# A change to a kernel

A Trainium2 kernel in raw Bass. Each change is traced through the code before it is run; then its result is given, and at the end why.

## The inputs

From the reference program:

~~~python
D_MODEL = 1024
BATCH = 1
SEQ = 512
DEPTH = 1
HEAD_DIM = 64
BLK = 128
A_GROUPS = ((128, 1), (512, 4), (2048, 16))
A_HEADS = 4
B_Q_HEADS = 8
B_KV_HEADS = 2
B_WINDOW = 128
C_HEADS = 4
N_BRANCH = 3
NUM_BUCKETS = 32
MAX_DISTANCE = max(w for w, _ in A_GROUPS)
D_FF = 4 * D_MODEL
CONV_WIDTH = 3
EPS = 1e-6
A_WIDTH = A_HEADS * HEAD_DIM
B_WIDTH = B_Q_HEADS * HEAD_DIM
C_WIDTH = C_HEADS * HEAD_DIM
B_GROUP = B_Q_HEADS // B_KV_HEADS
N_A_GROUP_HEADS = len(A_GROUPS) * A_HEADS
N_BIAS_HEADS = N_A_GROUP_HEADS + B_Q_HEADS
A_QKV_COLS = 3 * N_A_GROUP_HEADS * HEAD_DIM
B_Q_COLS = B_WIDTH
B_KV_COLS = 2 * B_KV_HEADS * HEAD_DIM
C_QKV_COLS = 3 * C_WIDTH
GATE_COLS = N_BRANCH * D_MODEL
OFF_B_Q = A_QKV_COLS
OFF_B_KV = OFF_B_Q + B_Q_COLS
OFF_C = OFF_B_KV + B_KV_COLS
OFF_GATE = OFF_C + C_QKV_COLS
IN_COLS = OFF_GATE + GATE_COLS
SCALE = HEAD_DIM ** -0.5
DEPTH_2 = 2
N_META = 16
CHUNK = 128
D_MIX = D_MODEL
RET_HEADS = 4
RET_DK = 128
RET_DV = 128
RET_THETA = 10000.0
def setup_inputs(seed=0):
    out = dict(first_inputs(seed))
    for name, value in second_inputs(seed + 1).items():
        if name != "x":
            out[name + "_2"] = value
    return out
def setup_inputs(seed=0):
    import zlib
    import numpy as np
    out = dict(_drawn_inputs(seed))
    spreads = {}
    factors = {'sinks': 4.407, 'diff_lambda_k1_2': 6.89, 'diff_lambda_k2_2': 8.0}
    for name, (base, spread) in spreads.items():
        noise = np.random.default_rng([zlib.crc32(name.encode()), seed]).standard_normal(out[name].shape)
        drawn = base * np.exp(spread * noise) if base else spread * noise
        out[name] = __import__('jax').numpy.asarray(drawn.astype(out[name].dtype))
    for name, factor in factors.items():
        out[name] = (out[name] * factor).astype(out[name].dtype)
    return out
~~~

## The kernel

This version passes the check below. Parts that the changes do not touch are left out, as marked.

~~~python
import math
from contextlib import ExitStack
import numpy as np
import concourse.bass as bass
from concourse import mybir
F32 = mybir.dt.float32
F32R = mybir.dt.float32r
ACT = mybir.ActivationFunctionType
ALU = mybir.AluOpType
AX = mybir.AxisListType
P = 128
DM = 1024
KT = DM // P
SEQ = 512
META = 16
T1, T2 = SEQ, SEQ + META
NBLK = SEQ // P
EPS = 1e-6
NEG = -1e30
HD = 64
SCALE = HD ** -0.5
# ... lines 22 to 29 left out
LAYERS = 2
FF2_TILES = 2816 // P
RQ, RK, DQ, DK, RV, DV, RG = 0, 4, 8, 12, 16, 20, 24
N_MIX = 28
# ... lines 34 to 73 left out
def program(nc, x_d, meta_d, stream_d, params_d, const1_d, const2_d, bias_lhs_d, bias_rhs_d, scratch, out_d):
    ctx = ExitStack()
    with ctx:
        def alloc(stack, name, shape, dt=F32):
            return stack.enter_context(nc.sbuf_tensor(name, shape, dt))
        def sem(name):
            return ctx.enter_context(nc.semaphore(name))
        xT = alloc(ctx, "xT", [P, KT, T2])
        h_hi = alloc(ctx, "h_hi", [P, KT, T2], F32R)
        h_lo = alloc(ctx, "h_lo", [P, KT, T2], F32R)
# ... lines 84 to 86 left out
        tmp = alloc(ctx, "tmp", [P, 4, T2])
# ... lines 88 to 91 left out
        stat = alloc(ctx, "stat", [P, 48])
# ... lines 93 to 99 left out
        neg_lam = alloc(ctx, "neg_lam", [P, LAYERS])
# ... lines 101 to 113 left out
        ident, ones, eps = par("ident"), par("ones"), par("eps")
# ... lines 115 to 145 left out
        def con2(name):
            a, n = CONST2[name]
            return const2[:, a:a + n]
# ... lines 149 to 154 left out
        with ExitStack() as s:
            f2_hi = alloc(s, "f2_hi", [P, FF2_TILES, T2], F32R)
            f2_lo = alloc(s, "f2_lo", [P, FF2_TILES, T2], F32R)
        with ExitStack() as s:
            yr_lo = alloc(s, "yr_lo", [P, RET_HEADS, T2], F32R)
            alloc(s, "mix_rk_dq", [P, DK - RK, T2])
            yd_lo = alloc(s, "yd_lo", [P, DIFF_HEADS, T2], F32R)
# ... lines 162 to 172 stand in the diff
            am = alloc(s, "am", [META, DIFF_HEADS, META])
# ... lines 174 to 180 stand in the diff
        ro_meta = alloc(ctx, "ro_meta", [META, 2, P])
        ro = tmp[:, 2:4, 0:SEQ]
        ps = ctx.enter_context(nc.psum_tensor("ps", [P, 8, 512], F32))
# ... lines 184 to 186 left out
        slot_free = [sem("slot_free0"), sem("slot_free1")]
# ... lines 188 to 194 left out
        x_new, h_hi_done, h_lo_done = sem("x_new"), sem("h_hi_done"), sem("h_lo_done")
# ... lines 196 to 212 left out
        half_a, px_free, swap_done, rope_done = sem("half_a"), sem("px_free"), sem("swap_done"), sem("rope_done")
        tanh_done, gate_done = sem("tanh_done"), sem("gate_done")
        dv_t, dv_read = sem("dv_t"), sem("dv_read")
        f_s, f_max, f_exp, f_a, f_t = sem("f_s"), sem("f_max"), sem("f_exp"), sem("f_a"), sem("f_t")
        f_read, f_o, od_read, m0_done = sem("f_read"), sem("f_o"), sem("od_read"), sem("m0_done")
        fm_s, fm_max, fm_exp, fm_a, fm_t = sem("fm_s"), sem("fm_max"), sem("fm_exp"), sem("fm_a"), sem("fm_t")
# ... lines 219 to 222 left out
        rt_done, rv_read, kd_done = sem("rt_done"), sem("rv_read"), sem("kd_done")
        sc_done, sd_done, st_done, state_done = sem("sc_done"), sem("sd_done"), sem("st_done"), sem("state_done")
        ro_done, bn_done, r_rstd_done, rn_done = sem("ro_done"), sem("bn_done"), sem("r_rstd_done"), sem("rn_done")
        rb_done, ry_done, rh_done, rl_done = sem("rb_done"), sem("ry_done"), sem("rh_done"), sem("rl_done")
# ... lines 227 to 235 left out
        def halves(ap, n):
            return ap.rearrange("p (a n) -> p a n", a=1 if n == T1 else 2)
        def bank(b, n):
            return ps[:, b:b + 1, 0:T1] if n == T1 else ps[:, b:b + 2, 0:T2 // 2]
# ... lines 240 to 315 left out
        HALF = T2 // 2
# ... lines 317 to 321 left out
        ND = len(diff_units)
        SLOT_P, SLOT_T = 4, 5
# ... lines 324 to 328 left out
        N_TB = 5
# ... lines 330 to 340 stand in the diff
        @block.sync
        def _(sp):
# ... lines 343 to 350 left out
            first = N_JOBS1 // 2
            for L in range(LAYERS):
# ... lines 353 to 358 left out
                first = u0 + N_MIX // 2
# ... lines 360 to 412 left out
        def _(act):
# ... lines 414 to 567 left out
            for part in range(2):
                u0 = U_FF1 + UNITS_FF1_HALF * part
                with act.Fori(0, FF1_HALF) as j:
                    jj = FF1_HALF * part + j
                    for s in range(2):
                        split_hi(*following(u0 // 2 + j, s))
                        act.wait_ge(slot_free[s], (G_FF1 + GROUPS_FF1_HALF * part) // 2 + j + 1)
                        nc.scalar.activation(cv[:, s, :], u_pad[:, s, 2:], ACT.Identity,
                                             scale=conv[:, at(jj + FF1_TILES * s), 2],
                                             bias=conv[:, at(jj + FF1_TILES * s), 3]).then_inc(tap_done, 1)
# ... lines 578 to 590 left out
            def ffn2(which, L):
                u0, g0, a0 = ffn2_base(which, L)
# ... lines 593 to 608 left out
            def mixer(L):
                u0, g0 = mix_base(L)
                def swap(p, part):
                    t = order[p]
                    ring = ringed.index(p)
                    cols, step = slice(HALF * part, HALF * (part + 1)), 32 if t >= DQ else 64
                    if p and not part:
                        act.wait_ge(half_a, (N_MIX - 1) * L + p)
# ... lines 617 to 629 left out
                def gate_tanh(p):
                    act.wait_ge(px_free, 2 * N_MIX * L + 2 * p + 2)
                    ring = ringed.index(p)
                    before = ringed[ring - 2]
                    act.wait_ge(rope_done, 32 * L + 2 * roped.index(before) + 2)
                    nc.scalar.activation(tmp[:, ring % 2, :], mix[:, order[p], :], ACT.Tanh, scale=0.5).then_inc(tanh_done, 1)
# ... lines 636 to 642 stand in the diff
                    act.wait_ge(f_max, ND * L + n + 1)
                    for m in range(2):
                        shift = stat[:, 8 + 4 * s + m:9 + 4 * s + m]
# ... lines 646 to 657 stand in the diff
                    h, b = diff_units[n]
# ... lines 659 to 665 stand in the diff
                    s = n % 2
# ... lines 667 to 674 stand in the diff
                    dst, src = yd_hi[:, h, 0:SEQ], ps[:, 5 if h == 3 else 2, :]
# ... lines 676 to 682 stand in the diff
                                         ACT.Copy).then_inc(fm_read, 1)
                def m_out():
                    act.wait_ge(fm_o, L + 1)
                    nc.scalar.activation(odm[:, :, :].rearrange("p a n -> p (a n)"), ps[0:META, 2, :], ACT.Copy)
                    for h in range(DIFF_HEADS):
                        last = nc.scalar.activation(sd[0:META, 0, h * P:(h + 1) * P], ps[0:META, 2, h * P:(h + 1) * P], ACT.Square,
                                                    scale=P ** -0.5, accum_out=m_small[:, 2, 4 + h:5 + h])
                    last.then_inc(odm_read, 1)
                def m_upper():
                    act.wait_ge(tb_done, N_TB * L + TB_AT["m"] + 1)
                    nc.scalar.activation(yd_hi[:, :, SEQ:T2], ps[:, 2, 0:DIFF_HEADS * META].rearrange("p (a n) -> p a n", n=META),
                                         ACT.Identity, scale=subw[:, L:L + 1]).then_inc(dh_done, 1)
# ... lines 695 to 701 stand in the diff
                def retention(p, point):
                    for h, stage in slot_r.get((p, point), []):
                        if stage == 1:
                            r_values(h)
                        if stage == 6:
                            r_upper(h)
                for p in range(N_MIX):
                    half, s = u0 + p // 2, p % 2
                    t, n_p, n_t = order[p], p - SLOT_P, p - SLOT_T
# ... lines 711 to 734 left out
                    if p == SLOT_TB3:
                        d_upper(3)
# ... lines 737 to 742 stand in the diff
                    for s in range(2):
                        split_hi(*following(u0 + i, s))
                        act.wait_ge(slot_free[s], g0 + i - N_MIX // 2 + 1)
                        h_upper(q, 2 * i + s - N_MIX, q + 2, T2)
                with act.Fori(N_MIX // 2, (N_MIX + KT) // 2) as i:
# ... lines 748 to 754 left out
        def _(dve):
# ... lines 756 to 977 left out
            for part in range(2):
                u0 = U_FF1 + UNITS_FF1_HALF * part
                g0 = G_FF1 + GROUPS_FF1_HALF * part
# ... lines 981 to 1001 left out
                with dve.Fori(0, KT // 2) as i:
                    for s in range(2):
# ... lines 1004 to 1008 left out
                        if part == 0:
                            V.tensor_copy(y, ps[:, 2 * s, :]).then_inc(slot_free[s], 1)
                        else:
                            V.tensor_tensor(y, y, ps[:, 2 * s, :], ALU.add).then_inc(slot_free[s], 1)
# ... lines 1013 to 1020 left out
            dve.wait_ge(const2_in, 16)
# ... lines 1022 to 1035 stand in the diff
                    split_lo(*following(u0 + j, 1))
                    dve.wait_ge(ah_done, a0 + j + 1)
                    V.tensor_tensor(tile(f2_lo, j, T2), tmp[:, 1, :], tile(f2_hi, j, T2).bitcast(F32), ALU.subtract
                                    ).then_inc(al_done, 1)
                V.memset(sumsq[:, :], 0.0)
                q = 3 + 3 * L + 2 * which
                with dve.Fori(0, KT // 2) as i:
                    for s in range(2):
                        for n in range(3):
                            c = 3 * s + n
# ... lines 1046 to 1052 stand in the diff
                dve.sem_inc(sumsq_done, 1)
                stat_inverse(q + 2, T2)
            def mixer(L):
                u0, g0 = mix_base(L)
                dmask = con2("dmask")
                decay = con2("decay").rearrange("p (h n) -> p h n", n=P)
                q_decay = con2("q_decay").rearrange("p (h n) -> p h n", n=P)
# ... lines 1060 to 1063 left out
                def evict(p, part):
                    t, cols = order[p], slice(HALF * part, HALF * (part + 1))
                    x, src = mix[:, t, cols], ps[:, px_banks(p)[part], 0:HALF]
                    if p in roped:
                        c, ring = 2 if t >= DQ else 0, ringed.index(p)
                        dve.wait_ge(swap_done, 32 * L + 2 * roped.index(p) + part + 1)
                        V.tensor_tensor(x, src, rope[:, c, cols], ALU.mult).then_inc(px_free, 1)
# ... lines 1071 to 1073 left out
                        V.tensor_tensor(x, x, swapped, ALU.add).then_inc(rope_done, 1)
                    else:
                        if p and not part:
                            dve.wait_ge(half_a, (N_MIX - 1) * L + p)
                        else:
                            dve.wait_ge(unit_done, 2 * u0 + p + 1)
                        V.tensor_tensor(x, src, rstd[:, cols], ALU.mult).then_inc(px_free, 1)
                def gate(p):
                    g = mix[:, order[p], :]
                    dve.wait_ge(tanh_done, 4 * L + order[p] - RG + 1)
                    V.scalar_tensor_tensor(g, tmp[:, ringed.index(p) % 2, :], 1.0, g, ALU.add, ALU.mult).then_inc(gate_done, 1)
                def d_max(n):
                    h, b = diff_units[n]
                    s, nk = n % 2, P * (b + 1)
                    dve.wait_ge(f_s, ND * L + n + 1)
                    end = META + nk if b < NBLK - 1 else nk
                    diag = ps[:, 3 * s:3 * s + 2, end - P:end]
# ... lines 1091 to 1122 stand in the diff
                    V.tensor_tensor(x, x, d_rstd[:, h % 2, :].unsqueeze(2).broadcast_to([P, NBLK, P]), ALU.mult
                                    ).then_inc(od_scaled, 1)
# ... lines 1125 to 1137 left out
                def m_norm():
                    dve.wait_ge(fm_exp, L + 1)
                    rec = m_small[:, 1, :]
# ... lines 1141 to 1148 left out
                    V.tensor_tensor(am[:, :, :], em[:, 0::2, :], em[:, 1::2, :], ALU.add).then_inc(fm_a, 1)
# ... lines 1150 to 1162 left out
                    return ap.unsqueeze(1).broadcast_to([P, NBLK, P])
                def r_keys(h):
# ... lines 1165 to 1171 stand in the diff
                    dve.wait_ge(sc_done, 4 * L + h + 1)
                    V.tensor_tensor(by_chunk(sd[:, s, :]), by_chunk(ps[:, b0, :]), each_chunk(decay[:, h, :]), ALU.mult)
                    V.tensor_tensor(sd_meta[:, s, :], ps[0:META, b0 + 2, 0:META], decay[0:META, h, 0:META], ALU.mult)
# ... lines 1175 to 1187 left out
                def r_stats(h):
                    s, b0 = h % 2, 3 * (h % 2)
                    dve.wait_ge(ro_done, 4 * L + h + 1)
# ... lines 1191 to 1205 left out
                def r_gated(h):
                    b0, w = 3 * (h % 2), gn_half[:, 4 * L + h:4 * L + h + 1]
                    dve.wait_ge(rb_done, 4 * L + h + 1)
                    dve.drain()
                    V.scalar_tensor_tensor(mix[:, RK + h, 0:SEQ], ps[:, b0 + 1, :], w, mix[:, RG + h, 0:SEQ], ALU.mult, ALU.mult)
                    V.scalar_tensor_tensor(mix[:, RK + h, SEQ:T2], ps[:, b0, 0:META], w, mix[:, RG + h, SEQ:T2], ALU.mult, ALU.mult
                                           ).then_inc(ry_done, 1)
                def r_lower(h):
                    dve.wait_ge(rh_done, 4 * L + h + 1)
                    V.tensor_tensor(yr_lo[:, h, :], mix[:, RK + h, :], yr_hi[:, h, :].bitcast(F32), ALU.subtract
                                    ).then_inc(rl_done, 1)
# ... lines 1217 to 1232 left out
                for p in range(N_MIX):
                    half, s = u0 + p // 2, p % 2
                    t, n_p, n_t = order[p], p - SLOT_P, p - SLOT_T
# ... lines 1236 to 1242 left out
                    if 0 <= n_p < ND:
                        d_max(n_p)
# ... lines 1245 to 1254 stand in the diff
                    if p - 1 in slot_tb or p - 1 == SLOT_TB3 - 1:
                        pass
# ... lines 1257 to 1264 left out
                    if 0 <= n_t < ND and n_t % 4 == 3:
# ... lines 1266 to 1274 stand in the diff
                q = 4 + 3 * L
                def out_pair(i):
                    for s in range(2):
# ... lines 1278 to 1284 stand in the diff
                dve.drain()
# ... lines 1286 to 1296 left out
        def _(pe):
            T = nc.tensor
            def unit(half, s, out, x_hi, x_lo, ks, n, start=True, stop=True, step=None):
                pe.wait_ge(lo_done, 2 * half + s + 1)
                for j, k in enumerate(ks):
                    if step is not None:
                        step(k)
                    for r, (w, x) in enumerate(((w_hi, x_hi), (w_hi, x_lo), (w_lo, x_hi))):
                        for p, c0, c1 in parts(n):
                            last = T.matmul(out[:, p, :], w[:, s, j * P:(j + 1) * P], x[:, k, c0:c1],
                                            start=start and j == 0 and r == 0,
                                            stop=stop and j == len(ks) - 1 and r == 2)
                last.then_inc(unit_done, 1)
# ... lines 1310 to 1316 left out
            def burst(q, r, n):
# ... lines 1318 to 1323 left out
                def step(k):
# ... lines 1325 to 1328 left out
            def streamed(q, r, n):
                def step(k):
                    if k == KT - 1:
                        sum_features(r, n)
                    pe.wait_ge(h_lo_done, KT * q + k + 1)
                return step
            step, rest = burst(0, 0, T1)
# ... lines 1336 to 1501 left out
            with pe.Fori(1, KT // 2) as i:
                for s in range(2):
                    pe.wait_ge(slot_free[s], G_OUT1 // 2 + i)
                    unit(U_OUT1 // 2 + i, s, bank(2 * s, T1), m_hi, m_lo, range(KT), T1)
            sum_features(1, T1)
            for part in range(2):
                half0 = (U_FF1 + UNITS_FF1_HALF * part) // 2
                slot0 = (G_FF1 + GROUPS_FF1_HALF * part) // 2
                def up_pair(j):
                    for s in range(2):
                        pe.wait_ge(slot_free[s], slot0 + j)
                        unit(half0 + j, s, bank(2 * s, T1), h_hi, h_lo, range(KT), T1)
                if part == 0:
                    step, rest = burst(1, 2, T1)
                    pe.wait_ge(slot_free[0], slot0)
                    unit(half0, 0, bank(0, T1), h_hi, h_lo, range(KT), T1, step=step)
                    rest()
                    pe.wait_ge(slot_free[1], slot0)
# ... lines 1520 to 1522 left out
                with pe.Fori(0, KT // 2) as i:
                    for s in range(2):
                        pe.wait_ge(slot_free[s], slot0 + FF1_HALF + i)
                        for n in range(2):
                            pe.wait_ge(al_done, FF1_HALF * part + KT * (n + 1))
# ... lines 1528 to 1548 stand in the diff
                    for s in range(2):
                        pe.wait_ge(slot_free[s], g0 + FF2_TILES + i)
# ... lines 1551 to 1557 stand in the diff
                def tile_ready(t):
                    p = where[t]
                    if p in roped:
                        pe.wait_ge(rope_done, 32 * L + 2 * roped.index(p) + 2)
                    else:
                        pe.wait_ge(px_free, 2 * N_MIX * L + 2 * p + 2)
                def unit_half(p, part):
                    s, half = p % 2, u0 + p // 2
                    if p >= 3:
                        pe.wait_ge(px_free, 2 * N_MIX * L + 2 * px_before(p) + part - 1)
# ... lines 1568 to 1574 left out
                def dv_transpose(h):
                    tile_ready(DV + h)
                    if h == 0:
                        pe.wait_ge(px_free, 2 * N_MIX * L + 6)
                    else:
                        pe.wait_ge(dv_read, 4 * L + h)
# ... lines 1581 to 1587 left out
                def d_products(n):
# ... lines 1589 to 1594 left out
                    else:
                        pe.wait_ge(px_free, 2 * N_MIX * L + 4 + 2 * n)
                    if b == NBLK - 1:
                        pe.wait_ge(dv_read, 4 * L + h + 1)
# ... lines 1599 to 1614 left out
                def d_transpose(n):
                    h, b = diff_units[n]
                    s = n % 2
# ... lines 1618 to 1625 stand in the diff
                    if b == 0:
                        pe.wait_ge(dv_read, 4 * L + h + 1)
                    pe.wait_ge(f_read, ND * L + n + 1)
# ... lines 1629 to 1631 left out
                    T.matmul(ps[:, 3 * s, 0:P], aT_meta[:, s, :], v_meta[:, 4 + h, :], start=False, stop=True).then_inc(f_o, 1)
                def d_back(h):
                    pe.wait_ge(od_scaled, 4 * L + h + 1)
                    pe.wait_ge(dv_read, 4 * L + min(h + 3, 4))
# ... lines 1636 to 1641 left out
                def m_products():
                    pe.wait_ge(dl_done, N_TB * L + TB_AT[1] + 1)
                    pe.wait_ge(dv_read, 4 * L + 4)
# ... lines 1645 to 1656 left out
                def m_transpose():
                    pe.wait_ge(fm_a, L + 1)
                    carry()
                    for h in range(DIFF_HEADS):
                        last = T.transpose(ps[0:META, 2, META * h:META * (h + 1)], am[:, h, :], ident[0:META, 0:META])
                    last.then_inc(fm_t, 1)
                def m_values():
# ... lines 1664 to 1670 stand in the diff
                    pe.wait_ge(dl_done, N_TB * L + TB_AT[2] + 1)
                    carry()
                    for h in range(DIFF_HEADS):
                        last = T.transpose(ps[:, 2, META * h:META * (h + 1)], odm[:, h, :], ident[0:META, 0:META])
                    last.then_inc(tb_done, 1)
                def r_transpose(h):
# ... lines 1677 to 1679 left out
                    if h < 2:
                        pe.wait_ge(od_read, ND * L + 15 + h)
# ... lines 1682 to 1690 left out
                    T.transpose(ps[0:META, b0 + 2, 0:P], mix[:, RV + h, SEQ:T2], ident).then_inc(rt_done, 1)
                def r_products(h):
                    s, b0 = h % 2, 3 * (h % 2)
                    tile_ready(RQ + h)
                    pe.wait_ge(rv_read, 4 * L + h + 1)
# ... lines 1696 to 1706 left out
                def r_values(h):
                    s, b0 = h % 2, 3 * (h % 2)
                    pe.wait_ge(sd_done, 4 * L + h + 1)
                    pe.wait_ge(state_done, 4 * L + h + 1)
                    for b in range(NBLK):
# ... lines 1712 to 1718 stand in the diff
                    for b in range(NBLK):
                        c = slice(b * P, (b + 1) * P)
                        T.transpose(ps[:, b0 + 1, c], ro[:, s, c], ident)
                    T.transpose(ps[:, b0, 0:META], ro_meta[:, s, :], ident[0:META, 0:META]).then_inc(rb_done, 1)
# ... lines 1723 to 1733 left out
                for p in range(N_MIX):
                    n_p, n_t = p - SLOT_P, p - SLOT_T
# ... lines 1736 to 1761 left out
                def out_part(i, s, ks, first=False, last_part=False):
                    pe.wait_ge(lo_done, 2 * (u0 + i) + s + 1)
                    for k in ks:
# ... lines 1765 to 1771 stand in the diff
                i0 = N_MIX // 2
# ... lines 1773 to 1798 stand in the diff
            sum_features(4 + 3 * LAYERS, T2)
def bucket(dist):
    exact = N_BUCKETS // 2
    nf = np.maximum(dist, 1).astype(np.float32)
    large = exact + (np.log(nf / np.float32(exact)) / np.float32(math.log(2048 / exact))
# ... lines 1804 to 1814 left out
def constants2():
    out = np.zeros((P, N_CONST2), np.float32)
    def put(name, a):
        c, n = CONST2[name]
        out[:a.shape[0], c:c + n] = a.reshape(a.shape[0], n)
# ... lines 1820 to 1823 left out
    put("cos_r", np.concatenate([np.cos(freq)] * 2))
    put("sin_r", np.concatenate([-np.sin(freq), np.sin(freq)]))
    inv = np.power(f(500000.0), -np.arange(0, 16, 2, dtype=f) / f(16)).astype(f)
    freq = (inv[:, None] * pos[None, :]).astype(f)
    cos, sin = np.ones((P, T2), f), np.zeros((P, T2), f)
    for m in range(2):
# ... lines 1830 to 1837 stand in the diff
    scale = P ** -0.5
    put("decay", np.stack([np.where(rel >= 0, np.exp(g * np.maximum(rel, 0)), 0.0) * scale for g in gamma], 1))
    put("q_decay", np.broadcast_to(np.exp(gamma[:, None] * (i + 1)), (P, RET_HEADS, P)))
    kd = np.exp(gamma[None, :] * (P - 1 - i)[:, None]) * scale
    put("k_decay", kd)
    put("k_decay_meta", kd[P - META:])
    put("dmask", np.where(i[None, :] > i[:, None], NEG, 0.0))
    return out
def kernel(**inp):
# ... lines 1847 to 1863 left out
    gate = tiles(w_in, off_gate + np.arange(3 * DM)).transpose(1, 0, 2, 3).reshape(3, KT, KT, P, P)
# ... lines 1865 to 1896 left out
    def put(name, v):
        c, n = PARAMS[name]
        params[:, c:c + n] = v.reshape(v.shape[0], n) if v.ndim > 1 else v
# ... lines 1900 to 1943 left out
~~~

## The check

Each version is built for the chip and then run in the instruction-level simulator with its race detector on. The run must end, and the outputs must be finite and agree with the reference within bounds. A version can fail by a data race, a semaphore race, a deadlock, NaN or inf, wrong values, a read of memory that it has not written, or a refusal by the build. The simulator fills memory that was never written with NaN and refuses most reads of bytes that still belong to an earlier tile. The race detector takes semaphore waits and drains, with what follows from them, as order. Queue order serves between TensorE's matmuls and transposes, except in the row-tile case below; on another engine it does not order a compute instruction's write after an earlier compute instruction's read, whatever the distance. It also counts as data races, when nothing orders them, two engines on one PSUM bank and 32-partition quadrant, reads included; two matmuls from different row tiles of one tiling mode into one bank and quadrant; and two Pool instructions in which different Q7 cores both read or both write the same 16 partitions, the cores being counted from each operand's start partition. A wait on an engine's compute instruction covers its earlier compute instructions. Most reads of SBUF or PSUM bytes last written under another tensor's name are refused, padding included.

## Change 1, to the kernel above

~~~diff
--- before.py
+++ after.py
@@ -162,11 +162,11 @@
             yr_hi = alloc(s, "yr_hi", [P, RET_HEADS, T2], F32R)
             yd_hi = alloc(s, "yd_hi", [P, DIFF_HEADS, T2], F32R)
         mix = alloc(ctx, "mix", [P, N_MIX, T2])
-        v_meta = alloc(ctx, "v_meta", [META, 8, P])
+        v_meta = alloc(ctx, "v_meta", [P, 8, P])
         rope = alloc(ctx, "rope", [P, 4, T2])
         e_prob = alloc(ctx, "e_prob", [P, 2, 2, T2])
         aT = alloc(ctx, "aT", [P, 2, SEQ])
-        aT_meta = alloc(ctx, "aT_meta", [META, 2, P])
+        aT_meta = alloc(ctx, "aT_meta", [P, 2, P])
         od = alloc(ctx, "od", [P, 2, NBLK, P])
         with ExitStack() as s:
             em = alloc(s, "em", [META, 2 * DIFF_HEADS, META])
@@ -174,7 +174,7 @@
             amT = alloc(s, "amT", [META, DIFF_HEADS, META])
             odm = alloc(s, "odm", [META, DIFF_HEADS, P])
         kd = alloc(ctx, "kd", [P, 2, 3, P])
-        kd_meta = alloc(ctx, "kd_meta", [META, 2, P])
+        kd_meta = alloc(ctx, "kd_meta", [P, 2, P])
         sd = alloc(ctx, "sd", [P, 2, SEQ])
         sd_meta = alloc(ctx, "sd_meta", [META, 2, META])
         state = alloc(ctx, "state", [P, 2, NBLK, P])
@@ -330,11 +330,13 @@
         slot_r = {(21, "a"): [(0, 1)], (22, "a"): [(0, 2)], (23, "a"): [(0, 4)], (24, "a"): [(0, 6)],
                   (22, "b"): [(1, 1)], (23, "b"): [(1, 2)], (24, "b"): [(1, 4)], (25, "b"): [(1, 6)],
                   (25, "a"): [(2, 1)], (26, "a"): [(2, 2)], (27, "a"): [(2, 4)],
-                  (26, "b"): [(3, 1)], (27, "b"): [(2, 6), (3, 2)]}
+                  (26, "b"): [(3, 1)], (27, "b"): [(3, 2)], "out": [(2, 6)]}
         def ffn2_base(which, L):
             return (U_B2 // 2 + UNITS_LAYER // 2 * L + which * (UNITS_FF2 + N_MIX + KT) // 2,
                     G_B2 // 2 + GROUPS_LAYER // 2 * L + which * (GROUPS_FF2 + KT) // 2,
                     FF1_TILES + FF2_TILES * (2 * L + which))
+        def ffn2_banks(which, L):
+            return (0, 2) if (which, L) == (0, 0) else (2, 0)
         def mix_base(L):
             return (U_B2 + UNITS_FF2) // 2 + UNITS_LAYER // 2 * L, (G_B2 + GROUPS_FF2) // 2 + GROUPS_LAYER // 2 * L
         block = ctx.enter_context(nc.Block())
@@ -636,7 +638,7 @@
                 def dv_copy(h):
                     act.wait_ge(dv_t, 4 * L + h + 1)
                     nc.scalar.activation(mix[:, DV + h, 0:SEQ], ps[:, 2, :], ACT.Copy)
-                    nc.scalar.activation(v_meta[:, 4 + h, :], ps[0:META, 5, 0:P], ACT.Copy).then_inc(dv_read, 1)
+                    nc.scalar.activation(v_meta[0:META, 4 + h, :], ps[0:META, 5, 0:P], ACT.Copy).then_inc(dv_read, 1)
                 def d_exps(n):
                     h, b = diff_units[n]
                     s, nk = n % 2, P * (b + 1)
@@ -646,12 +648,12 @@
                         total = stat[:, 16 + 4 * s + m:17 + 4 * s + m]
                         if b < NBLK - 1:
                             last = nc.scalar.activation(e_prob[:, s, m, 0:META + nk], ps[:, 3 * s + m, 0:META + nk], ACT.Exp,
-                                                        bias=shift, scale=SCALE, accum_out=total)
+                                                        bias=shift, accum_out=total)
                         else:
                             nc.scalar.activation(e_prob[:, s, m, META:T2], ps[:, 3 * s + m, :], ACT.Exp,
-                                                 bias=shift, scale=SCALE, accum_out=total)
+                                                 bias=shift, accum_out=total)
                             last = nc.scalar.activation(e_prob[:, s, m, 0:META], ps[:, 3 * s + 2, META * m:META * (m + 1)],
-                                                        ACT.Exp, bias=shift, scale=SCALE,
+                                                        ACT.Exp, bias=shift,
                                                         accum_out=stat[:, 18 + 4 * s + m:19 + 4 * s + m])
                     last.then_inc(f_exp, 1)
                 def d_copy(n):
@@ -659,7 +661,7 @@
                     s, nk = n % 2, P * (b + 1)
                     act.wait_ge(f_t, ND * L + n + 1)
                     nc.scalar.activation(aT[:, s, 0:nk], ps[:, 3 * s + 1, 0:nk], ACT.Copy)
-                    src = ps[0:META, 3 * s + 1, 3 * P:4 * P] if b < NBLK - 1 else ps[0:META, 3 * s + 2, 0:P]
+                    src = ps[:, 3 * s + 1, 3 * P:4 * P] if b < NBLK - 1 else ps[:, 3 * s + 2, 0:P]
                     nc.scalar.activation(aT_meta[:, s, :], src, ACT.Copy).then_inc(f_read, 1)
                 def d_out(n):
                     h, b = diff_units[n]
@@ -667,8 +669,8 @@
                     if h >= 2:
                         act.wait_ge(tb_done, N_TB * L + TB_AT[h - 2] + 1)
                     act.wait_ge(f_o, ND * L + n + 1)
-                    nc.scalar.activation(od[:, h % 2, b, :], ps[:, 3 * s, 0:P], ACT.Copy)
-                    nc.scalar.activation(state[:, s, 0, :], ps[:, 3 * s, 0:P], ACT.Square, scale=P ** -0.5,
+                    nc.scalar.activation(od[:, h % 2, b, :], ps[:, 3 * s, 0:P], ACT.Identity, scale=stat[:, 24 + 4 * s:25 + 4 * s])
+                    nc.scalar.activation(state[:, s, 0, :], ps[:, 3 * s, 0:P], ACT.Square, scale=stat[:, 40 + s:41 + s],
                                          accum_out=d_ssq[:, h % 2, b:b + 1]).then_inc(od_read, 1)
                 def d_upper(h):
                     act.wait_ge(tb_done, N_TB * L + TB_AT[h] + 1)
@@ -676,7 +678,7 @@
                     nc.scalar.activation(dst, src, ACT.Identity, scale=subw[:, L:L + 1]).then_inc(dh_done, 1)
                 def m_exps():
                     act.wait_ge(fm_max, L + 1)
-                    nc.scalar.activation(em[:, :, :], em[:, :, :], ACT.Exp, scale=SCALE).then_inc(fm_exp, 1)
+                    nc.scalar.activation(em[:, :, :], em[:, :, :], ACT.Exp).then_inc(fm_exp, 1)
                 def m_copy():
                     act.wait_ge(fm_t, L + 1)
                     nc.scalar.activation(amT[:, :, :].rearrange("p a n -> p (a n)"), ps[0:META, 2, 0:DIFF_HEADS * META],
@@ -695,7 +697,7 @@
                 def r_values(h):
                     act.wait_ge(rt_done, 4 * L + h + 1)
                     nc.scalar.activation(mix[:, RV + h, 0:SEQ], ps[:, 3 * (h % 2), :], ACT.Copy)
-                    nc.scalar.activation(v_meta[:, h, :], ps[0:META, 3 * (h % 2) + 2, 0:P], ACT.Copy).then_inc(rv_read, 1)
+                    nc.scalar.activation(v_meta[0:META, h, :], ps[0:META, 3 * (h % 2) + 2, 0:P], ACT.Copy).then_inc(rv_read, 1)
                 def r_upper(h):
                     act.wait_ge(ry_done, 4 * L + h + 1)
                     nc.scalar.activation(yr_hi[:, h, :], mix[:, RK + h, :], ACT.Copy).then_inc(rh_done, 1)
@@ -737,6 +739,7 @@
                     retention(p, "b")
                     if t >= RG:
                         gate_tanh(p)
+                r_upper(2)
                 r_upper(3)
                 q = 4 + 3 * L
                 def out_pair(i):
@@ -1022,14 +1025,15 @@
             stat_inverse(4, T2)
             def ffn2(which, L):
                 u0, g0, a0 = ffn2_base(which, L)
+                at_bank = ffn2_banks(which, L)
                 with dve.Fori(0, FF2_TILES) as j:
                     r = halves(rstd[:, :], T2)
                     dve.drain()
                     dve.wait_ge(unit_done, 2 * (u0 + j) + 1)
-                    V.tensor_tensor(halves(tmp[:, 0, :], T2), bank(0, T2), r, ALU.mult).then_inc(slot_free[0], 1)
+                    V.tensor_tensor(halves(tmp[:, 0, :], T2), bank(at_bank[0], T2), r, ALU.mult).then_inc(slot_free[0], 1)
                     split_lo(*following(u0 + j, 0))
                     dve.wait_ge(unit_done, 2 * (u0 + j) + 2)
-                    V.tensor_tensor(halves(tmp[:, 1, :], T2), bank(2, T2), r, ALU.mult).then_inc(slot_free[1], 1)
+                    V.tensor_tensor(halves(tmp[:, 1, :], T2), bank(at_bank[1], T2), r, ALU.mult).then_inc(slot_free[1], 1)
                     dve.drain()
                     dve.wait_ge(silu_done, a0 - FF1_TILES + j + 1)
                     V.tensor_tensor(tmp[:, 1, :], tmp[:, 1, :], tmp[:, 0, :], ALU.mult).then_inc(a_tmp, 1)
@@ -1046,7 +1050,7 @@
                             split_lo(*following(u0 + FF2_TILES + 3 * i + c // 2, c % 2))
                         dve.wait_ge(unit_done, 2 * (u0 + FF2_TILES) + 6 * i + 3 * s + 3)
                         x = tile(xT, 2 * i + s, T2)
-                        V.scalar_tensor_tensor(halves(x, T2), bank(2 * s, T2), 0.5, halves(x, T2), ALU.mult, ALU.add
+                        V.scalar_tensor_tensor(halves(x, T2), bank(at_bank[s], T2), 0.5, halves(x, T2), ALU.mult, ALU.add
                                                ).then_inc(slot_free[s], 1)
                         new_x(q, 2 * i + s, x)
                 dve.drain()
@@ -1091,32 +1095,31 @@
                     V.tensor_tensor(diag, diag, dmask.unsqueeze(1).broadcast_to([P, 2, P]), ALU.add)
                     dve.drain()
                     neg = stat[:, 8 + 4 * s:10 + 4 * s]
-                    V.tensor_reduce(neg, ps[:, 3 * s:3 * s + 2, 0:end], AX.X, ALU.max)
+                    last = V.tensor_reduce(neg, ps[:, 3 * s:3 * s + 2, 0:end], AX.X, ALU.max, negate=True)
                     if b == NBLK - 1:
                         main = stat[:, 32 + 4 * s:34 + 4 * s]
-                        V.tensor_reduce(main, ps[:, 3 * s + 2, 0:2 * META].rearrange("p (a n) -> p a n", n=META), AX.X, ALU.max)
+                        V.tensor_reduce(main, ps[:, 3 * s + 2, 0:2 * META].rearrange("p (a n) -> p a n", n=META), AX.X, ALU.max,
+                                        negate=True)
                         dve.drain()
-                        V.tensor_tensor(neg, neg, main, ALU.max)
-                    dve.drain()
-                    V.tensor_scalar(neg, neg, -SCALE, None, ALU.mult).then_inc(f_max, 1)
+                        last = V.tensor_tensor(neg, neg, main, ALU.min)
+                    last.then_inc(f_max, 1)
                 def d_norm(n):
                     h, b = diff_units[n]
                     s, nk = n % 2, P * (b + 1)
                     dve.wait_ge(f_exp, ND * L + n + 1)
-                    rec = stat[:, 24 + 4 * s:26 + 4 * s]
+                    rec, total = stat[:, 24 + 4 * s:26 + 4 * s], stat[:, 16 + 4 * s:18 + 4 * s]
                     if b == NBLK - 1:
-                        V.tensor_tensor(rec, stat[:, 16 + 4 * s:18 + 4 * s], stat[:, 18 + 4 * s:20 + 4 * s], ALU.add)
+                        V.tensor_tensor(total, total, stat[:, 18 + 4 * s:20 + 4 * s], ALU.add)
                         dve.drain()
-                        V.reciprocal(rec, rec)
-                    else:
-                        V.reciprocal(rec, stat[:, 16 + 4 * s:18 + 4 * s])
+                    V.reciprocal(rec, total)
                     dve.drain()
-                    V.tensor_tensor(rec[:, 1:2], rec[:, 1:2], neg_lam[:, L:L + 1], ALU.mult)
+                    V.tensor_scalar(stat[:, 40 + s:41 + s], rec[:, 0:1], P ** -0.5, None, ALU.mult)
+                    V.scalar_tensor_tensor(rec[:, 1:2], total[:, 0:1], neg_lam[:, L:L + 1], rec[:, 1:2], ALU.mult, ALU.mult)
                     dve.drain()
                     e0, e1 = e_prob[:, s, 0, 0:nk + META], e_prob[:, s, 1, 0:nk + META]
-                    V.tensor_scalar(e1, e1, rec[:, 1:2], None, ALU.mult)
-                    dve.drain()
-                    V.scalar_tensor_tensor(e0, e0, rec[:, 0:1], e1, ALU.mult, ALU.add).then_inc(f_a, 1)
+                    V.scalar_tensor_tensor(e0, e1, rec[:, 1:2], e0, ALU.mult, ALU.add).then_inc(f_a, 1)
+                V.memset(v_meta[:, :, :], 0.0)
+                V.memset(kd_meta[:, :, :], 0.0)
                 def d_scale(h):
                     dve.wait_ge(d_rstd_done, 4 * L + h + 1)
                     x = od[:, h % 2, :, :]
@@ -1165,7 +1168,7 @@
                     s, b1 = h % 2, 3 * (h % 2) + 1
                     dve.wait_ge(rt_done, 4 * L + h + 1)
                     V.tensor_scalar(kd[:, s, :, :], by_chunk(ps[:, b1, 0:3 * P]), con2("k_decay")[:, h:h + 1], None, ALU.mult)
-                    V.tensor_scalar(kd_meta[:, s, :], ps[0:META, b1, 3 * P:4 * P], con2("k_decay_meta")[0:META, h:h + 1], None,
+                    V.tensor_scalar(kd_meta[0:META, s, :], ps[0:META, b1, 3 * P:4 * P], con2("k_decay_meta")[0:META, h:h + 1], None,
                                     ALU.mult).then_inc(kd_done, 1)
                 def r_decay(h):
                     s, b0 = h % 2, 3 * (h % 2)
@@ -1245,10 +1248,10 @@
                     if p == SLOT_MP:
                         m_max()
                     retention(p, "a")
+                    if 0 <= n_p < ND:
+                        d_norm(n_p)
                     evict(p, 1)
                     retention_rest(p, "a")
-                    if 0 <= n_p < ND:
-                        d_norm(n_p)
                     if p == SLOT_MP:
                         m_norm()
                     split_lo(*following(half, s))
@@ -1266,9 +1269,11 @@
                         d_scale(n_t // 4)
                     if p and order[p - 1] >= RG:
                         gate(p - 1)
+                gate(N_MIX - 1)
+                r_gated(2)
                 r_stats(3)
                 r_norm(3)
-                gate(N_MIX - 1)
+                r_lower(2)
                 r_gated(3)
                 r_lower(3)
                 V.memset(sumsq[:, :], 0.0)
@@ -1278,7 +1283,7 @@
                         split_lo(*following(u0 + i, s))
                         dve.wait_ge(unit_done, 2 * (u0 + i) + s + 1)
                         x = tile(xT, 2 * i + s - N_MIX, T2)
-                        V.tensor_tensor(halves(x, T2), halves(x, T2), bank((0, 6)[s], T2), ALU.add).then_inc(slot_free[s], 1)
+                        V.tensor_tensor(halves(x, T2), halves(x, T2), bank((6, 0)[s], T2), ALU.add).then_inc(slot_free[s], 1)
                         new_x(q, 2 * i + s - N_MIX, x)
                 with dve.Fori(N_MIX // 2, (N_MIX + KT) // 2) as i:
                     out_pair(i)
@@ -1528,21 +1533,22 @@
                             unit(half0 + FF1_HALF + 2 * i + s, n, bank(2 * s, T1), f1_hi, f1_lo,
                                  range(KT * n, KT * (n + 1)), T1, start=n == 0, stop=n == 1)
             sum_features(3, T1)
-            def first_pair(u0, g0, step, rest=None):
+            def first_pair(u0, g0, at_bank, step, rest=None):
                 pe.wait_ge(slot_free[0], g0)
-                unit(u0, 0, bank(0, T2), h_hi, h_lo, range(KT), T2, step=step)
+                unit(u0, 0, bank(at_bank[0], T2), h_hi, h_lo, range(KT), T2, step=step)
                 if rest is not None:
                     rest()
                 pe.wait_ge(slot_free[1], g0)
-                unit(u0, 1, bank(2, T2), h_hi, h_lo, range(KT), T2)
+                unit(u0, 1, bank(at_bank[1], T2), h_hi, h_lo, range(KT), T2)
             def ffn2(which, L):
                 u0, g0, a0 = ffn2_base(which, L)
+                at_bank = ffn2_banks(which, L)
                 def up_pair(j):
                     for s in range(2):
                         pe.wait_ge(slot_free[s], g0 + j)
-                        unit(u0 + j, s, bank(2 * s, T2), h_hi, h_lo, range(KT), T2)
+                        unit(u0 + j, s, bank(at_bank[s], T2), h_hi, h_lo, range(KT), T2)
                 if which == 1:
-                    first_pair(u0, g0, streamed(4 + 3 * L, 6 + 3 * L, T2))
+                    first_pair(u0, g0, at_bank, streamed(4 + 3 * L, 6 + 3 * L, T2))
                 with pe.Fori(1, FF2_TILES) as j:
                     up_pair(j)
                 with pe.Fori(0, KT // 2) as i:
@@ -1551,7 +1557,7 @@
                         for n in range(3):
                             c, ks = 3 * s + n, range(KT * n, min(KT * (n + 1), FF2_TILES))
                             pe.wait_ge(al_done, a0 + ks[-1] + 1)
-                            unit(u0 + FF2_TILES + 3 * i + c // 2, c % 2, bank(2 * s, T2), f2_hi, f2_lo, ks, T2,
+                            unit(u0 + FF2_TILES + 3 * i + c // 2, c % 2, bank(at_bank[s], T2), f2_hi, f2_lo, ks, T2,
                                  start=n == 0, stop=n == 2)
             def mixer(L):
                 u0, g0 = mix_base(L)
@@ -1618,8 +1624,8 @@
                     pe.wait_ge(f_a, ND * L + n + 1)
                     for i in range(b + 1):
                         T.transpose(ps[:, 3 * s + 1, i * P:(i + 1) * P], e_prob[:, s, 0, META + i * P:META + (i + 1) * P], ident)
-                    dst = ps[0:META, 3 * s + 1, 3 * P:4 * P] if b < NBLK - 1 else ps[0:META, 3 * s + 2, 0:P]
-                    T.transpose(dst, e_prob[:, s, 0, 0:META], ident).then_inc(f_t, 1)
+                    dst = ps[:, 3 * s + 1, 3 * P:4 * P] if b < NBLK - 1 else ps[:, 3 * s + 2, 0:P]
+                    T.transpose(dst, e_prob[:, s, 0, 0:P], ident).then_inc(f_t, 1)
                 def d_values(n):
                     h, b = diff_units[n]
                     s = n % 2
@@ -1664,7 +1670,7 @@
                     pe.wait_ge(fm_read, L + 1)
                     carry()
                     for h in range(DIFF_HEADS):
-                        last = T.matmul(ps[0:META, 2, h * P:(h + 1) * P], amT[:, h, :], v_meta[:, 4 + h, :], start=True, stop=True)
+                        last = T.matmul(ps[0:META, 2, h * P:(h + 1) * P], amT[:, h, :], v_meta[0:META, 4 + h, :], start=True, stop=True)
                     last.then_inc(fm_o, 1)
                 def m_back():
                     pe.wait_ge(odm_scaled, L + 1)
@@ -1712,7 +1718,7 @@
                         c = slice(b * P, (b + 1) * P)
                         T.matmul(ps[:, b0 + 2, c], sd[:, s, c], mix[:, RV + h, c], start=True, stop=False)
                         T.matmul(ps[:, b0 + 2, c], mix[:, RQ + h, c], state[:, s, b, :], start=False, stop=True)
-                    T.matmul(ps[0:META, b0, 0:P], sd_meta[:, s, :], v_meta[:, h, :], start=True, stop=True).then_inc(ro_done, 1)
+                    T.matmul(ps[0:META, b0, 0:P], sd_meta[:, s, :], v_meta[0:META, h, :], start=True, stop=True).then_inc(ro_done, 1)
                 def r_back(h):
                     s, b0 = h % 2, 3 * (h % 2)
                     pe.wait_ge(rn_done, 4 * L + h + 1)
@@ -1765,7 +1771,7 @@
                         y_hi, y_lo = (yr_hi, yr_lo) if k < 4 else (yd_hi, yd_lo)
                         for r, (w, x) in enumerate(((w_hi, y_hi), (w_hi, y_lo), (w_lo, y_hi))):
                             for p, c0, c1 in parts(T2):
-                                last = T.matmul(bank((0, 6)[s], T2)[:, p, :], w[:, s, k * P:(k + 1) * P], x[:, k % 4, c0:c1],
+                                last = T.matmul(bank((6, 0)[s], T2)[:, p, :], w[:, s, k * P:(k + 1) * P], x[:, k % 4, c0:c1],
                                                 start=first and k == ks[0] and r == 0, stop=last_part and k == ks[-1] and r == 2)
                     if last_part:
                         last.then_inc(unit_done, 1)
@@ -1773,26 +1779,31 @@
                 for s in range(2):
                     pe.wait_ge(slot_free[s], g0)
                 pe.wait_ge(dl_done, N_TB * (L + 1))
+                pe.wait_ge(px_free, 2 * N_MIX * (L + 1))
+                out_part(i0, 0, range(4, 8), first=True)
+                r_back(2)
+                r_values(3)
                 pe.wait_ge(ry_done, 4 * L + 3)
-                out_part(i0, 0, range(4, 8), first=True)
-                r_values(3)
-                pe.wait_ge(px_free, 2 * N_MIX * (L + 1))
                 out_part(i0, 1, range(4, 8), first=True)
+                pe.wait_ge(rl_done, 4 * L + 2)
+                out_part(i0, 0, range(0, 2))
+                out_part(i0, 1, range(0, 2))
                 r_back(3)
                 pe.wait_ge(rl_done, 4 * L + 3)
-                out_part(i0, 0, range(0, 3))
+                out_part(i0, 0, range(2, 3))
+                out_part(i0, 1, range(2, 3))
                 pe.wait_ge(rl_done, 4 * L + 4)
                 out_part(i0, 0, range(3, 4), last_part=True)
-                out_part(i0, 1, range(0, 4), last_part=True)
+                out_part(i0, 1, range(3, 4), last_part=True)
                 with pe.Fori(i0 + 1, (N_MIX + KT) // 2) as i:
                     for s in range(2):
                         pe.wait_ge(slot_free[s], g0 + i - i0)
                         out_part(i, s, [4, 5, 6, 7, 0, 1, 2, 3], first=True, last_part=True)
             step, rest = burst(2, 4, T2)
-            first_pair(*ffn2_base(0, 0)[:2], step, rest)
+            first_pair(*ffn2_base(0, 0)[:2], ffn2_banks(0, 0), step, rest)
             for L in range(LAYERS):
                 if L:
-                    first_pair(*ffn2_base(0, L)[:2], streamed(2 + 3 * L, 4 + 3 * L, T2))
+                    first_pair(*ffn2_base(0, L)[:2], ffn2_banks(0, L), streamed(2 + 3 * L, 4 + 3 * L, T2))
                 ffn2(0, L)
                 mixer(L)
                 ffn2(1, L)
@@ -1830,8 +1841,9 @@
         for part, sign in ((0, -1), (1, 1)):
             rows = slice(HD * m + 32 * part, HD * m + 32 * part + 8)
             cos[rows], sin[rows] = np.cos(freq), sign * np.sin(freq)
-    put("cos_d", cos)
-    put("sin_d", sin)
+    root_scale = f(math.sqrt(SCALE))
+    put("cos_d", cos * root_scale)
+    put("sin_d", sin * root_scale)
     gamma = np.log(1.0 - 2.0 ** (-5.0 - np.arange(RET_HEADS)))
     i = np.arange(P)
     rel = i[None, :] - i[:, None]
~~~

### Trace

1. Inventory, in diff order.
 - `v_meta`, `aT_meta`, `kd_meta` go from 16 to 128 partitions.
 - `slot_r` moves (2,6) to key `"out"`. New `ffn2_banks`.
 - ACT writes `v_meta[0:META]`. The exps lose `scale=SCALE`. `d_copy` reads 128 partitions. `d_out` scales by `stat[24+4s]` and `stat[40+s]`. `r_upper(2)` moves to the tail.
 - DVE: `ffn2` banks; `d_max` negated; `d_norm` unnormalised; two memsets; `d_norm` before `evict(p, 1)`; reordered tail; out banks (6,0).
 - PE: `ffn2` banks; 128-column meta transpose; `[0:META]` slices; tail reordered.
 - Constants: `cos_d`, `sin_d` times sqrt(SCALE).

2. Space. The Bass allocator reserves a tile's bytes on all 128 partitions, so 16 to 128 partitions changes no offset. Overlay from the freed `f2` stack: `f2_hi` is 22·528·4 = 46464 B and `f2_lo` runs to 92928. `mix` takes 59136, `v_meta` 59136–63232, `rope` to 71680, `e_prob` to 80128, `aT` to 84224, `aT_meta` to 85248, `od` to 89344, `kd` to 92416, `kd_meta` to 93440. The inner stack `em`+`am`+`amT`+`odm` = 512+256+256+2048 = 3072 equals `kd`, so it does not touch `kd_meta`.

3. Are rows 16–127 of `v_meta` stale bytes of `f2_lo`? `V.memset(v_meta[:, :, :], 0.0)` stands in the body of `mixer(L)`, so it runs once per layer, after `ffn2(0, L)` rewrote those bytes. Before it, DVE waited for `unit_done` up to 2(u0+22)+6·3+3+3 = 2(u0+22)+24, all 24 down units, so PE's reads of `f2_lo` are over, and those followed `al_done` of DVE's writes. The later ACT write of `dv_copy` to rows 0–15 waits `dv_t`; `dv_transpose` waits `tile_ready`, an eviction that DVE issues after the memset. Ordered on both sides. `kd_meta` gets the same treatment, then DVE's own write in `r_keys`, far later and past drains.

4. Does the K=128 meta product in `d_values` stay right? Rows 16–127 of `aT_meta` hold transposed `e_prob` columns 16–127, finite weights; the matching `v_meta` rows are 0. At b=0 the written width is META+128 = 144, at least 128, so no unwritten column is read. The state product lines are left out; zeros on both sides serve either slicing.

5. PSUM of the transpose. b=0..2: main columns reach at most 3P, meta at 3P:4P, now all rows, all of which `d_copy` reads. b=3: bank 3s+2, columns 0:P. That bank already carried 128-row scores, read by `d_max` on all partitions and waited through `f_exp`, `f_a`. Retention's reuse waits `od_read` 15+h, later than ACT's copy.

6. Softmax algebra. a = (1/t0)(e0 + neg_lam·(t0/t1)·e1). The code gives `rec[1]` = total0·neg_lam·(1/t1), e0 = e1·rec1 + e0, then `od` = ps·rec0, and Square uses rec0·P^-0.5. Equal. Each read after write in `d_norm` has a drain: total, reciprocal, rec1. With b=3 the negated maxima combine by `ALU.min`, which is minus the maximum. The removed drain stood before the removed multiplication; `last` is the reduce or the min, which completes `neg`.

7. Scale. q (t ≥ DQ) and k both take the rope rows of `cos_d`/`sin_d`, so scores gain SCALE once; unrotated rows have cos = 1 times the root, sin 0. Main, meta and `em` exps all drop SCALE. `m_max` is left out.

8. New cross-engine reads: ACT `d_out(n)` reads `stat[24+4s]` and `stat[40+s]`; `d_norm(n+2)` overwrites them. SLOT_P=4 and SLOT_T=5 put `d_out(n)` at p=n+5 and `d_exps(n+2)` at p=n+6, and `d_norm(n+2)` waits `f_exp` of the latter, which covers the former. `total`, now also written by DVE, is rewritten by ACT only after `f_max` n+2, which follows `d_norm(n)`. The width 48 holds column 41; any other users of 40–41 would lie in left-out lines.

9. Can `d_norm(n_p)` before `evict(p, 1)` hang? It needs `d_exps(n_p)`, which waits `f_max`, already incremented. `swap`, which ACT may do earlier in the slot, needs PE units gated on `px_free` of earlier tiles, not `evict(p, 1)`. `gate_tanh(p)`, which does need it, closes ACT's slot. No cycle appears.

10. Mixer tail. PE: `px_free` complete, so banks 6–7 are free for `out_part(i0, 0)`. Then `r_back(2)` (needs `rn_done` 3, from the earlier slots) writes banks 0 and 1; `r_values(3)` banks 3 and 5; `ry_done` 3 before `out_part(i0, 1)` into 0–1. DVE: `gate(27)`, `r_gated(2)` (needs `rb_done` 3), `r_stats(3)` (needs `ro_done` 4, already behind `r_back(2)` on PE), `r_norm(3)`, `r_lower(2)` (needs ACT `r_upper(2)`, after `ry_done` 3), then head 3. PE takes `rl_done` 2, `r_back(3)`, then 3, 4. Every wait is met by something earlier in the chain. k runs 4–7, 0–1, 2, 3 for each s, with start only at k=4 and stop only at k=3. DVE evicts `(6, 0)[s]`, matching.

11. `ffn2_banks`: (0,0) follows FF1, which uses bank 2s, and keeps (0,2). `ffn2(1, L)` uses 2–3 for s=0, last used by heads 2 and 3 of retention and closed by `rl_done` 4; s=1 uses 0–1 behind `slot_free[1]`, whose last evictor read bank 0. `ffn2(0, 1)` inherits (2,0). The next mixer's p=0 banks are left out; later tiles follow its full stream over `h_lo_done`, hence the last eviction.

12. Name overlays: `r_lower(2)` puts `yr_lo[2]` over RQ+2 and `r_upper(2)` puts `yr_hi[2]` over RV+2, now later than before, and PE's `r_values(2)` has ended by then. The key `"out"` does not disturb `slot_r.get((p, point), [])`; other users are unseen.

13. Weighing: the riskiest new access is the 128-row read of `v_meta`, closed by the memset in each layer; next the `stat` reads in `d_out`, closed by `f_exp`. No printed line fails. The remaining doubt is in left-out lines: first mixer banks, stat columns. The forecast is a pass.

Verdict before the run: it passes the check (chance of passing: 79 in 100).

### Result

The version passed the check. It also gave the right result on a Trainium2 chip.

## Why change 1 passed

A near version failed with a data race:

~~~text
PsumBankConflict: PSUM bank conflict (core 0): DVE READ(ps) and the earlier PE WRITE(ps) both use PSUM bank 0, partitions 0-31, and nothing orders them: the earlier instruction is PE instruction #9763 and engine DVE is only synchronized with PE instructions through #9738.
Prior Instruction I-11824 :  PE Matmult wait:S[h_lo_done]>=37 out=[dt.float32@ps_set:[[4096, 128], [1, 264]]] in=[dt.float32r@h_hi_set+2112:[[4224, 128], [1, 264]], dt.float32r@w_hi_set+512:[[2048, 128], [1, 128]]] start_tensor_calc=False stop_tensor_calc=False tile_size=(128, 128) tile_position=(0, 0) 
[cut]
~~~

From that version to this one (the hunks that bear on the fault; 4 others are left out):

~~~diff
--- before.py
+++ after.py
@@ -336,4 +336,6 @@
                     G_B2 // 2 + GROUPS_LAYER // 2 * L + which * (GROUPS_FF2 + KT) // 2,
                     FF1_TILES + FF2_TILES * (2 * L + which))
+        def ffn2_banks(which, L):
+            return (0, 2) if (which, L) == (0, 0) else (2, 0)
         def mix_base(L):
             return (U_B2 + UNITS_FF2) // 2 + UNITS_LAYER // 2 * L, (G_B2 + GROUPS_FF2) // 2 + GROUPS_LAYER // 2 * L
@@ -1531,19 +1534,20 @@
                                  range(KT * n, KT * (n + 1)), T1, start=n == 0, stop=n == 1)
             sum_features(3, T1)
-            def first_pair(u0, g0, step, rest=None):
+            def first_pair(u0, g0, at_bank, step, rest=None):
                 pe.wait_ge(slot_free[0], g0)
-                unit(u0, 0, bank(0, T2), h_hi, h_lo, range(KT), T2, step=step)
+                unit(u0, 0, bank(at_bank[0], T2), h_hi, h_lo, range(KT), T2, step=step)
                 if rest is not None:
                     rest()
                 pe.wait_ge(slot_free[1], g0)
-                unit(u0, 1, bank(2, T2), h_hi, h_lo, range(KT), T2)
+                unit(u0, 1, bank(at_bank[1], T2), h_hi, h_lo, range(KT), T2)
             def ffn2(which, L):
                 u0, g0, a0 = ffn2_base(which, L)
+                at_bank = ffn2_banks(which, L)
                 def up_pair(j):
                     for s in range(2):
                         pe.wait_ge(slot_free[s], g0 + j)
-                        unit(u0 + j, s, bank(2 * s, T2), h_hi, h_lo, range(KT), T2)
+                        unit(u0 + j, s, bank(at_bank[s], T2), h_hi, h_lo, range(KT), T2)
                 if which == 1:
-                    first_pair(u0, g0, streamed(4 + 3 * L, 6 + 3 * L, T2))
+                    first_pair(u0, g0, at_bank, streamed(4 + 3 * L, 6 + 3 * L, T2))
                 with pe.Fori(1, FF2_TILES) as j:
                     up_pair(j)
~~~

The easiest place to break is the hand-over from `out_part` to `ffn2(1, L)`. With `bank((6, 0)[s], T2)`, the s=1 output sum lies in banks 0–1, and DVE frees it through `slot_free[1]`. The only `slot_free` wait before the s=0 unit of `first_pair` is on `slot_free[0]`, which shows only that bank 6 was read; the unit's waits on `lo_done` and, up to k=4, on `h_lo_done` do not cover the s=1 eviction either, as the message shows.

The near version still used `bank(0, T2)` for that unit. Its message names a PE matmul with `h_lo_done` >= 37 = 8·4+4+1, so q=4 and k=4. The offsets agree: 2112 = 4·528 in `h_hi`, 512 = 4·128 in `w_hi`, so s=0. That is the first unit of `ffn2(1, 0)`, writing bank 0. The message, as cut, does not print the DVE instruction, but its counts place it. In that unit k=0 to 3 take 4·6 = 24 matmuls, so #9763 is the 25th and #9738 is the matmul before the unit, the last of the s=1 output sum. A DVE read of bank 0 that has waited for PE up to there and no further is the s=1 eviction of the last output pair.

`return (0, 2) if (which, L) == (0, 0) else (2, 0)` moves s=0 to banks 2–3 and puts s=1 in banks 0–1, where `pe.wait_ge(slot_free[1], g0)` waits for that eviction. The original kernel was safe because its s=0 output sum itself used bank 0.

The message supplies the rule: PE and DVE on one bank and quadrant need an order. The Trainium skill's PSUM page calls it a hardware error. The near version on a chip: not run.

The trace in hindsight. The forecast was right. Step 11 decided it: "s=1 uses 0–1 behind `slot_free[1]`, whose last evictor read bank 0" is the protection the near version lacked. Recounted: 46464, 59136, 93440 and the 3072 of the inner stack hold, as do the 24 down units. Step 8's ACT slot order, step 9's account of `swap` and the freedom of banks 6–7 in step 10 rested on lines left out. Step 11's first mixer banks did too. The pass settles, for the simulator, the doubts over those banks and over `stat` columns 40–41.

To carry over. When accumulators swap PSUM banks between slots, check at each hand-over to the next phase that the waits before its first write cover the last reader of that same bank, not merely of the same slot number.
